# A change to a kernel

A Trainium2 kernel in raw Bass. Each change is traced through the code before it is run; then its result is given, and at the end why.

## The inputs

From the reference program:

~~~python
D_MODEL = 2048
BATCH = 1
SEQ = 256
DEPTH = 1
DEC_BATCH = 8
DEC_SEQ = 4
PAST_LEN = 2048
PAGE_SIZE = 128
MIX_A = D_MODEL // 2
MIX_B = D_MODEL - MIX_A
A_HEAD = 64
A_HEADS = MIX_A // A_HEAD
A_DECAY_RANK = 64
A_ICL_RANK = 64
A_GATE_RANK = 128
A_GN_EPS = A_HEAD * 1e-5
B_HEADS = 4
B_DV = MIX_B // B_HEADS
B_DQK = B_DV // 2
B_CONV = 4
B_CHUNK = 64
PEER_HEADS = 8
PEER_NKEYS = 128
PEER_NEXP = PEER_NKEYS * PEER_NKEYS
PEER_DKEY = 256
PEER_TOPK = 16
PEER_BLOCK = 128
NORM_EPS = 1e-6
A_SHIFT_COLS = 3 * MIX_A + A_DECAY_RANK + A_ICL_RANK + A_GATE_RANK
B_QK_COLS = 2 * B_HEADS * B_DQK
B_REST_COLS = 2 * MIX_B + 2 * B_HEADS
N_IN = A_SHIFT_COLS + B_QK_COLS + B_REST_COLS
A_SPLITS = (MIX_A, 2 * MIX_A, 3 * MIX_A, 3 * MIX_A + A_DECAY_RANK, 3 * MIX_A + A_DECAY_RANK + A_ICL_RANK)
B_SPLITS = (MIX_B, 2 * MIX_B, 2 * MIX_B + B_HEADS)
kernel_name = 'hybrid_rwkv7_mlstm_peer_step'
~~~

The reference program's inputs, by name, type and shape:

~~~text
x_prompt: float32 [1, 256, 2048]
x_sample: float32 [8, 4, 2048]
c_prompt: float32 [1, 2048]
c_sample: float32 [8, 2048]
state_rwkv_shift: float32 [1, 8, 3328]
state_rwkv_wkv: float32 [1, 8, 16, 64, 64]
state_mlstm_conv: float32 [1, 8, 3, 1024]
state_mlstm_C: float32 [1, 8, 4, 128, 256]
state_mlstm_n: float32 [1, 8, 4, 128]
state_mlstm_m: float32 [1, 8, 4]
w_ada: float32 [1, 2048, 12288]
b_ada: float32 [1, 12288]
norm_mix_g: float32 [1, 2048]
w_in: float32 [1, 2048, 6408]
a_mu: float32 [1, 3328]
a_w0: float32 [1, 1024]
a_w2: float32 [1, 64, 1024]
a_a0: float32 [1, 1024]
a_a2: float32 [1, 64, 1024]
a_g2: float32 [1, 128, 1024]
a_kk: float32 [1, 1024]
a_ka: float32 [1, 1024]
a_rk: float32 [1, 16, 64]
a_lnw: float32 [1, 1024]
a_lnb: float32 [1, 1024]
b_conv_w: float32 [1, 4, 1024]
b_conv_b: float32 [1, 1024]
b_ig_bias: float32 [1, 4]
b_fg_bias: float32 [1, 4]
b_norm_g: float32 [1, 1024]
w_out: float32 [1, 2048, 2048]
norm_ffn_g: float32 [1, 2048]
peer_wq: float32 [1, 2048, 2048]
peer_keys: float32 [1, 2, 8, 128, 128]
peer_u: float32 [1, 16384, 2048]
peer_v: float32 [1, 16384, 2048]
w_ada_final: float32 [2048, 4096]
b_ada_final: float32 [4096]
norm_final_g: float32 [2048]
~~~

## The kernel

This version passes the check below. Parts that the changes do not touch are left out, as marked.

~~~python
import math
from contextlib import ExitStack
import numpy as np
import concourse.bass as bass
from concourse import mybir
F32 = mybir.dt.float32
F32R = mybir.dt.float32r
U32 = mybir.dt.uint32
ALU = mybir.AluOpType
ACT = mybir.ActivationFunctionType
AX = mybir.AxisListType
P = 128
D = 2048
# ... lines 14 to 29 left out
PH, NK, TOPK = 8, 128, 16
NEG = -3.0e38
def columns(sizes):
    at, out = 0, {}
# ... lines 34 to 38 left out
LEVELS = 6
# ... lines 40 to 48 left out
RING_SLOTS = 4
# ... lines 50 to 52 left out
M_RING = (M_PRM + PRM_N + 7) // 8 * 8
# ... lines 54 to 63 left out
QUARTER = NK // 4
# ... lines 65 to 67 left out
M_ACTS = M_H2HI + KT * N
# ... lines 69 to 71 left out
M_HOT = M_X1 + KT * N
GATHERED = 80
VN = N - GATHERED
# ... lines 75 to 81 left out
CHUNK = VN // 8
STEPS = GATHERED // 2
M_HL = M_ACTS + QUARTER * (N + VN)
M_PICKS = M_HL + 16 * VN
M_SPREAD = M_H2 + 4 * D
M_SMALL = M_HOT
# ... lines 88 to 96 left out
        at, n = cols[name]
# ... lines 98 to 127 left out
    at, n = CST1["sel"]
# ... lines 129 to 154 left out
def build(nc, T):
    ctx = ExitStack()
    with ctx:
        kept = ctx.enter_context(nc.sbuf_tensor("kept", [P, M_BASE], F32))
        staged = ctx.enter_context(nc.sbuf_tensor("staged", [P, ARENA - M_BASE], F32))
        ps = [ctx.enter_context(nc.psum_tensor(f"bank{i}", [P, 512], F32)) for i in range(8)]
        sems = {}
        def S(name):
            if name not in sems:
                sems[name] = ctx.enter_context(nc.semaphore(name))
            return sems[name]
# ... lines 166 to 172 left out
        def cst0(name, rows=P):
# ... lines 174 to 179 left out
        def aux(name, *dims, rows=P):
            return words(M_AUX + AUX[name][0], *(dims or (AUX[name][1],)), rows=rows)
        def over(v, axis, n):
            v = v.unsqueeze(axis)
            return v.broadcast_to([n if i == axis else d for i, d in enumerate(v.shape)])
# ... lines 185 to 188 left out
        ring = [words(M_RING + i * D, D) for i in range(RING_SLOTS)]
        silc = words(M_SILC, KT, 32)
        adas = words(M_ADAS, D)
# ... lines 192 to 210 left out
        row = {n: words(q2 + j * N, N, rows=BH) for j, n in enumerate(ROWS)}
# ... lines 212 to 214 left out
        mo = words(q3 + MT * NS * 3 + AT * NS, NS, rows=BH)
# ... lines 216 to 233 left out
        assert 2 * DW + 2 * SM <= 4 * ZQS
        kwm, qwm = words(q4, 2, P), words(q4 + 2 * P, NB, SM)
        past = words(q4 + 2 * P + NB * SM, DV)
        assert 2 * P + NB * SM + DV <= 4 * (ZXW + 1)
# ... lines 238 to 245 left out
        assert q10 <= za, (q10, za)
# ... lines 247 to 261 left out
        headed = words(M_AUX, N, rows=64, first=64)
# ... lines 263 to 273 left out
        assert m3 + 2 * MT * CH + MT * NB <= za
# ... lines 275 to 279 left out
        assert 4 * HW + MT * AHD <= KT * N
# ... lines 281 to 289 left out
        assert s0 + 1024 <= m2
# ... lines 291 to 298 left out
        assert M_X1 + X_FRONT * N <= m3
# ... lines 300 to 303 left out
        assert M_ACTS + KT * N <= A_HI and M_SMALL + 1200 + KT * NK <= ARENA
        m4 = M_ACTS + QUARTER * N
# ... lines 306 to 309 left out
        assert m2 + 5 * N + 8 * SM + 2 * NS <= M_X1
# ... lines 311 to 314 left out
        assert A_HI + 2 * KT * AW <= gain2_at
        m_yhi = (m4 + KT * N + 2 * N + KT * NS + SM + 7) // 8 * 8
        assert m_yhi + KT * N <= m2
# ... lines 318 to 321 left out
        assert 4 * GR * NK <= QUARTER * N
# ... lines 323 to 326 left out
        part = words(M_SMALL + 256, 2, PH, TOPK)
# ... lines 328 to 334 left out
        stage = [words(M_VACT + b * GATE_TOKENS * 3 * QUARTER, 3, GATE_TOKENS, QUARTER) for b in range(2)]
        gates_in = [words(M_HOT + b * CHUNK * QUARTER, CHUNK * QUARTER) for b in range(2)]
        gates_dram = nc.dram_tensor("gates_spill", (3, P, N * QUARTER), F32, kind="Internal").ap()
        late_acts = nc.dram_tensor("late_acts", (NK * NK * GATHERED, 1), F32, kind="Internal").ap()
        pick_at = words(M_PICKS, 3, GATHERED).bitcast(U32)
        pick_f = words(M_PICKS + 3 * GATHERED, 2, GATHERED)
        picked_acts = words(M_PICKS + 5 * GATHERED, GATHERED)
        rows_in = [[words(M_H2 + (4 * h + g) * D // 2, D // 2) for g in range(4)] for h in range(2)]
        spread_acts = words(M_SPREAD, 2, 4, SM)
        late_y = words(M_H2, D)
        acts = [words(M_ACTS + b * QUARTER * N, QUARTER, VN) for b in range(2)]
        late = words(M_ACTS + QUARTER * VN, QUARTER, GATHERED)
        acts_spill = nc.dram_tensor("acts_spill", (2, P, QUARTER, VN), F32, kind="Internal").ap()
# ... lines 348 to 354 left out
        assert nc.lookup_mloc(staged).addr == base + 4 * M_BASE
# ... lines 356 to 361 left out
        ring_lo = parts("ring_lo", M_RING, RING_SLOTS, D)
        hi_front = [parts("hi_front0", q5, D), parts("hi_front1", M_ADAS, D)]
        hi_peer = parts("hi_peer", M_HI2, 2, D)
        sel_r = parts("sel_r", m3 + 2 * MT * CH + MT * NB, BH * P)
        inv_hi, inv_lo = parts("inv_hi", M_AUX + AUX["wg"][0], N), parts("inv_lo", M_AUX + AUX["wg"][0] + N, N)
        assert m3 + 2 * MT * CH + MT * NB + BH * P <= za and 2 * N <= KT * 36
        h_hi, h_lo = parts("h_hi", q5 + D, KT, N), parts("h_lo", M_H, KT, N)
        assert q5 + D + KT * N <= za
        early = [words(q5 + D + KT * N + b * D, D) for b in range(2)]
        assert (q5 + D + KT * N) % 8 == 0 and q5 + D + KT * N + 2 * D <= za + MT * N
# ... lines 372 to 374 left out
        hi_out = [parts("hi_out0", za + MT * N, D), parts("hi_out1", M_AUX + AUX["w2"][0], D)]
        assert m_yhi + KT * N <= m2 and za + MT * N + D <= ARENA and D <= 2 * MIX
# ... lines 377 to 388 left out
        n_p = n_q + KT
        SEG = QUARTER
        segments = [("u", 0), ("u", 1), ("u", 2), ("u", 3), ("v", 2), ("v", 3), ("v", 0), ("v", 1)]
        n_end = n_p + len(segments) * SEG
        n_late = n_p + 4 * SEG
        LATE_TILES = 4 * SEG
        V_ORDER = [q for what, q in segments[4:]]
        PASSES, PASS = 4, SEG // 4
        def gathered_after(step):
# ... lines 398 to 414 stand in the diff
        LATE_TURNED_AT = LATE_COPIED_AT + 1
        LATE_ADDED_AT = LATE_TURNED_AT + 2
        LATE_SQUARES_AT = LATE_ADDED_AT - 1
# ... lines 418 to 428 stand in the diff
            eng.wait_ge(landed[n % RING_SLOTS], (i + (n // RING_SLOTS + 1)) * 16)
        def dense_index(n):
            return n - n_z if n < n_ada1 else n - n_wo + 50
        def v_place(m):
            return V_ORDER[m // SEG], m % SEG // PASS, m % PASS
# ... lines 434 to 441 stand in the diff
            return (1, 0) if n_wo <= n < n_q else (0, 1)
        SPLITS = {"h": (4, 5), "y": (8, 1)}
        HI_BASE = {"h": 1, "y": 21, "a": 30, "h2": 51}
        SPLIT_BASE = {"h": 1, "y": 21, "a": 30, "h2": 51}
        YN_POOL = [3, 6, 9, 12, 14]
        YN_ACT = [kt for kt in range(KT) if kt not in YN_POOL]
        LATE_SUMS = range(8, KT - 4)
        def a_count(kt):
            return 1 + 5 * (kt // 4) + kt % 4 + 1
# ... lines 451 to 464 left out
        def head_rows(f, n=8):
            return slice(64 + 32 * (f // 4), 64 + 32 * (f // 4) + n)
        PART = [slice(64 * e, 64 * e + 64) for e in range(2)]
        QUAD = [slice(32 * e, 32 * e + 32) for e in range(4)]
# ... lines 469 to 472 left out
        def t_sums(it, level, q, e):
            last = level == LEVELS - 1
            return (4 * (LEVELS - 2) + 2) * it + 4 * (level - 1) + (q if last else 2 * q + e) + 1
# ... lines 476 to 491 left out
        EARLY_PARTS = 2
        EARLY_BODIES = 4 * EARLY_PARTS
        STATES_LANDED = 16 * BH // 2
        EARLY_LANDED = 16 * 2 * EARLY_BODIES
# ... lines 496 to 500 left out
        def _(sp):
            def load(n, src, i=0, wait=True):
                if wait:
                    sp.wait_ge(used, i * RING_SLOTS + (n - RING_SLOTS + 1))
                sp.dma_start(ring[n % RING_SLOTS], src).then_inc(landed[n % RING_SLOTS], 16)
            def ada(j):
                part = ada_order[j]
                w, at = (T["w_ada"], part * D) if part < 6 else (T["w_adaf"], (part - 6) * D)
                for b in range(4):
                    for q in range(4):
                        n = ada_tile(j, b) + q
                        src = w[q * 512:(q + 1) * 512, at + b * 512:at + (b + 1) * 512]
                        if n >= RING_SLOTS:
                            sp.wait_ge(used, n - RING_SLOTS + 1)
                        sp.dma_start(ring[n % RING_SLOTS].rearrange("p (k c) -> p k c", k=4),
                                     src.rearrange("(k p) c -> p k c", p=P)).then_inc(landed[n % RING_SLOTS], 16)
            def tiles(n, src, count, at=0):
                with sp.Fori(0, count // RING_SLOTS) as i:
                    for j in range(RING_SLOTS):
                        load(n + j, src[bass.ds(i * RING_SLOTS + (at + j), 1)].rearrange("o p c -> (o p) c"), i)
            def load_gates(q, i, chunk):
                slot = chunk % 2
                sp.wait_ge(S("gates_applied"), i * 4 + (8 * (q - 1) + chunk + 1))
                at = bass.ds(i * (4 * CHUNK * QUARTER) + chunk * CHUNK * QUARTER, CHUNK * QUARTER)
                sp.dma_start(gates_in[slot], gates_dram[q - 1][:, at]).then_inc(S(f"gates_in{slot}"), 16)
            def load_z(j, at, i=0):
                src = T["w_in"][at] if isinstance(i, int) else T["w_in"][bass.ds(i * 4 + at, 1)].rearrange("o p c -> (o p) c")
                load(n_z + j, src, i)
            def load_early(q, body, i=0):
                at = G_A * D + body * 512
                cols = slice(at, at + 512) if isinstance(i, int) else bass.ds(i * 512 + at, 512)
                if q >= 2 or body or not isinstance(i, int):
                    sp.wait_ge(S("rows_used"), i * 4 + (4 * body + q - 1))
                sp.dma_start(early[q % 2].rearrange("p (k c) -> p k c", k=4),
                             T["w_ada"][q * 512:(q + 1) * 512, cols].rearrange("(k p) c -> p k c", p=P)
                             ).then_inc(S(f"beside{q % 2}_landed"), 16)
            def load_body(z_j, z_at, body, last=False, i=0):
# ... lines 538 to 541 left out
                if not last:
# ... lines 543 to 552 left out
            for src, dst in ((T["n0"], aux("n0")), (T["m0"], aux("m0", rows=BH)), (T["shift0"], aux("shift")),
# ... lines 554 to 560 left out
            load_body(32, 8, 7, last=True)
# ... lines 562 to 566 left out
            def load_out(j, i):
                load(n_wo + j, T["w_out"][bass.ds(i * RING_SLOTS + j, 1)].rearrange("o p c -> (o p) c"), i)
            with sp.Fori(0, 1) as i:
                for j in range(RING_SLOTS):
# ... lines 571 to 576 left out
            with sp.Fori(1, KT // RING_SLOTS) as i:
                for j in range(RING_SLOTS):
                    load_out(j, i)
            tiles(n_q, T["w_q"], RING_SLOTS)
            sp.wait_ge(used, n_q)
            sp.dma_start(keys, T["keys"]).then_inc(S("side_moved"), 16)
            tiles(n_q + RING_SLOTS, T["w_q"], KT - RING_SLOTS, RING_SLOTS)
            v_dram = T["peer_v"].rearrange("(a b) d -> b a d", b=NK)
            for s, (what, q) in enumerate(segments):
                n0 = n_p + s * SEG
                if what == "u" and q < 2:
                    tiles(n0, T["peer_u"], SEG, q * QUARTER)
                elif what == "u":
# ... lines 590 to 592 left out
                    with sp.Fori(0, 2) as i:
                        for j in range(8):
                            load(n0 + j, T["peer_u"][bass.ds(i * 8 + (q * QUARTER + j), 1)].rearrange("o p c -> (o p) c"),
                                 i * 2)
                            if j % 2 == 1:
                                load_gates(q - 1, i, j // 2)
                    tiles(n0 + SEG // 2, T["peer_u"], SEG // 2, q * QUARTER + SEG // 2)
            def load_acts(q, t):
                own = slice(4 * t, 4 * t + 4)
                sp.dma_start(acts[q][:, own, :], acts_spill[q][:, own, :]).then_inc(S(f"beside{q}_landed"), 16)
            for m in range(LATE_TILES):
                n = n_late + m
                q, at, t = v_place(m)
                src = v_dram[q * QUARTER + 4 * t:q * QUARTER + 4 * t + 4, :, at * 512:(at + 1) * 512]
# ... lines 607 to 614 stand in the diff
                    if at == 1 and m // SEG == 1 + b:
                        if t == 0:
                            sp.wait_ge(S("acts_split"), 2 * SEG * (1 + b))
                        load_acts(b, t)
            for b in range(KT // 2):
                sp.wait_ge(S("y_done_act"), sum(kt < 2 * b + 2 for kt in YN_ACT))
                if any(kt // 2 == b for kt in YN_POOL):
                    sp.wait_ge(S("y_done_pool"), sum(kt < 2 * b + 2 for kt in YN_POOL))
                if b == 2:
# ... lines 624 to 628 left out
        def _(pool):
            for name, count in (("z_free", 2), ("zq_free", 2), ("zx_free", 2), ("out_free", 2), ("q_free", 2),
                                ("hot_done", 3), ("gelu_done", 4), ("gates_copied", 3), ("gates_stored0", 16),
                                ("gates_stored1", 16), ("g_mul", 3), ("x1_squared", 1), ("gates_applied", 2)):
                pool.sem_inc(S(name), count)
            def store_c(h):
                pool.wait_ge(S("upd_used"), (h + 1) * NS)
                pool.dma_start(T["c_s"][h], cring[:, h % 2]).then_inc(S(f"c_stored{h % 2}"), 16)
                pool.dma_start(T["c_p"][h], c_out[:, h % 2]).then_inc(S(f"cp_stored{h % 2}"), 16)
            def lo(n, i=0):
                for at, c in enumerate(half_order(n)):
                    cols = slice(c * D // 2, (c + 1) * D // 2)
# ... lines 641 to 651 stand in the diff
                        lo(n + j, i)
            lo_tiles(n_z, 48)
            for j in range(48, 50):
                lo(n_z + j)
            pool.wait_ge(used, n_z + 50)
            for h in range(BH):
                if h >= 2:
                    pool.wait_ge(S(f"c_stored{h % 2}"), 16)
                pool.dma_start(cring[:, h % 2], T["c0"][h]).then_inc(S(f"rows{h % 2}_landed"), 16)
# ... lines 661 to 674 left out
            for p in range(PAIRS):
# ... lines 676 to 680 left out
                for i in range(LEVELS):
# ... lines 682 to 687 left out
                    if p == 0 and (i == 3 or i == 4):
                        half = slice(4 * (i - 3), 4 * (i - 3) + 4)
# ... lines 690 to 705 left out
            for j in range(2):
                lo(n_wo + j)
            for j in range(2, RING_SLOTS):
                lo(n_wo + j)
            pool.wait_ge(S("wkv_new"), MT)
            pool.dma_start(T["wkv_s"], wkv_s).then_inc(S("wkv_stored"), 16)
            lo_tiles(n_wo + RING_SLOTS, KT - RING_SLOTS)
            pool.wait_ge(S("wkv_stored"), 32)
            lo_tiles(n_q, KT)
# ... lines 715 to 740 stand in the diff
            for at, kt in enumerate(LATE_SUMS):
                pool.wait_ge(S("squares"), 1 + KT + kt + 1)
                if at:
                    pool.wait_ge(S("late_sum"), at)
                pool.tensor_tensor(ysq[:, 0], ysq[:, 0], ysq[:, kt], ALU.add).then_inc(S("late_sum"), 1)
            pool.wait_ge(S("final_step"), 4)
            pool.tensor_tensor(yn[:, :, TP:N], yn[:, :, TP:N], over(xs3, 1, KT), ALU.mult).then_inc(S("final_step"), 1)
            pool.wait_ge(S("final_step"), 5)
            pool.tensor_tensor(samp(yn), samp(yn), over(mods[:, SH_F, :, 1:], 3, TS), ALU.add).then_inc(S("y_done"), 1)
# ... lines 750 to 754 left out
        def _(pe):
# ... lines 756 to 771 left out
            def ada_step(j, quarter, q):
                nth = 4 * j + quarter
                if q == 0 and j:
                    pe.wait_ge(S("ada_copied"), nth - 3 if j == 1 else nth - 1)
# ... lines 776 to 780 left out
                for i in range(4):
                    if j >= 2 + EARLY_PARTS:
                        for half in range(2):
                            mm = matmul(out[QUAD[2 * (i % 2) + half], 0:2 * P], silc[:, 4 * q + i, :],
                                        ring[n % RING_SLOTS][:, i * 512 + half * 256:i * 512 + (half + 1) * 256],
                                        q == 0 and i < 2, q == 3 and i >= 2)
                        continue
                    for g in range(4):
                        mm = matmul(out[32 * g:32 * g + 32, 0:P], silc[:, 4 * q + i, :],
                                    ring[n % RING_SLOTS][:, i * 512 + g * P:i * 512 + (g + 1) * P],
                                    q == i == 0, q == i == 3)
                mm.then_inc(used, 1)
# ... lines 793 to 795 left out
            def early_step(i, q):
                pe.wait_ge(S(f"beside{q % 2}_landed"), i * 32 + 16 * (q // 2 + 1))
# ... lines 798 to 804 left out
                mm.then_inc(S("rows_used"), 1)
            def early_turn(i):
                pe.wait_ge(S("ada_copied"), i + 9)
                at = slice(0, 4 * NS) if isinstance(i, int) else bass.ds(i * (4 * NS), 4 * NS)
                matmul(ps[7][:, at], early_row, cst1("fold")).then_inc(S("ada_turned"), 1)
            def ada_more(count):
                ada_places.append(count)
                for _ in range(min(count, len(pending))):
# ... lines 813 to 818 left out
            def dense(n, hi, lo, i, bank, split=None, middle=None):
                w_hi, w_lo = hi_slot(n), ring_lo[:, n % RING_SLOTS]
                rows = [*range(MT, KT), *range(MT)] if split == "y" else [*range(KT)]
                for kt in range(KT):
                    ka = rows[kt]
                    if kt == 8 and middle == "norm":
                        x1_norm_sum()
                    elif kt == 8 and middle is not None:
                        early_step(i, middle)
                    if kt % 8 == 0:
                        pe.wait_ge(S("lo_ready"), i * 8 + (lo_halves(n) + kt // 8 + 1))
# ... lines 830 to 832 left out
                    elif split == "y":
                        if kt % 8 == 0:
                            pe.wait_ge(S("act_split"), SPLIT_BASE["y"] + (1 if kt == 0 else 1 + MT))
                    elif split and kt % SPLITS[split][0] == 0:
                        pe.wait_ge(S("act_split"), SPLIT_BASE[split] + SPLITS[split][1] * (kt // SPLITS[split][0] + 1))
                    cols = slice(ka * P, (ka + 1) * P)
                    kh = y_at(ka) if split == "y" else ka
                    for e, (w, a, at) in enumerate(((w_hi, hi, kh), (w_hi, lo, ka), (w_lo, hi, kh))):
                        mm = matmul(ps[bank][:, 0:a.shape[2]], w[:, cols], a[:, at, :], kt == 0 and e == 0,
                                    kt == KT - 1 and e == 2)
                mm.then_inc(used, 1)
# ... lines 844 to 856 left out
            for step in range(16):
                ada_step(0, step // 4, step % 4)
                for _ in range((step >= FIRST_SUM_STEP[0]) + (step >= FIRST_SUM_STEP[1])):
                    mm = first_norm_sum(summed)
                    summed = summed + 1
            assert summed == KT
# ... lines 863 to 885 left out
            for j in range(4):
                pe.wait_ge(S("z_free"), j + 1)
                dense(n_z + j, h_hi, h_lo, 0, j % 2, "h", {1: 0, 2: 2}.get(j))
                if j == 0:
                    gate_part(3).then_inc(S("gates_ready"), 1)
                elif j < 3:
                    early_step(0, 2 * j - 1)
            early_turn(0)
            with pe.Fori(1, EARLY_BODIES) as i:
                for j in range(4):
                    pe.wait_ge(S("z_free"), i * 4 + (j + 1))
                    dense(n_z + j, h_hi, h_lo, i, j % 2, "h", {0: 0, 2: 3}.get(j))
# ... lines 898 to 900 left out
            with pe.Fori(0, 12 - EARLY_BODIES) as i:
                for j in range(4):
                    pe.wait_ge(S("z_free"), i * 4 + (4 * EARLY_BODIES + j + 1))
                    dense(n_z + 4 * EARLY_BODIES + j, h_hi, h_lo, i, j % 2, "h")
            def row_spread(u):
                q, h = u // BH, u % BH
                matmul(ps[2 + u % 6][:, 0:N], cst1("sel", BH, P, rows=BH)[:, h, :],
# ... lines 908 to 918 left out
            for h in range(BH):
                mm = matmul(ps[0][:, h * SM:(h + 1) * SM], cst1("sel", BH, P, rows=BH)[:, h, :], row["wi"][:, 0:SM])
# ... lines 921 to 933 left out
            for u, (what, b, g) in enumerate(fills):
                if u >= 4:
                    pe.wait_ge(S("turn_done"), u - 3)
                elif u == 2:
                    pe.wait_ge(S("cols_done"), 1)
                    pe.wait_ge(S("bc_done"), 2 * BH)
                for j in range(4):
                    src = bv[:, 4 * g + j] if what == "v" else qk[:, BH + j]
# ... lines 942 to 960 left out
            for h in range(BH):
                pe.wait_ge(S("s_ready"), h + 1)
                pe.wait_ge(S(f"rows{h % 2}_landed"), 16 * (h // 2 + 1))
# ... lines 964 to 1000 left out
                matmul(ps[4][:, DV + 1:DV + 1 + NB], ktok_s[0:SM, h, :], cst1("seq", rows=SM)).then_inc(S("upd_ready"), 1)
# ... lines 1002 to 1018 left out
            for i, f in enumerate(HEAD_ORDER):
                if i >= 4:
                    pe.wait_ge(S("kk_done"), i - 3)
                matmul(ps[head_bank(f)][:, 0:N], cst1("sel")[head_rows(f), (f % 4) * P:(f % 4 + 1) * P],
                       words(M_AUX, N, rows=8, first=head_rows(f).start)).then_inc(S("head_spread"), 1)
# ... lines 1024 to 1160 left out
            st = slice(TP, N)
# ... lines 1162 to 1241 left out
            def new_states(fi, e, only=None):
                lhsT, rhs = ((Btok_s, SAm), (ktok_s2, vm))[e]
                for hp in range(2) if only is None else (only,):
# ... lines 1245 to 1256 left out
            assert not pending
            ada_turn(7)
            pe.wait_ge(S("y_taken"), CH + 1)
            for f in range(MT):
                if f >= 4:
                    pe.wait_ge(S("centred"), f - 3)
                elif f == 2:
# ... lines 1264 to 1309 left out
            pe.wait_ge(S("side_moved"), 16)
# ... lines 1311 to 1329 left out
            def u_segment(s, q):
                n0 = n_p + s * SEG
                def u_tile(i, j):
                    pe.wait_ge(S("gelu_done"), i * 4 + (q * SEG + j + 1))
                    dense(n0 + j, h2_hi, h2_lo, i, j)
                if q == 1:
                    for j in range(4):
                        u_tile(0, j)
                        if j == 1:
                            pe.wait_ge(S("picks_ready"), 1)
                            for b in range(3):
                                turn_picks(b)
                    pe.wait_ge(S("picks_copied"), 1)
                    with pe.Fori(0, GATE_BODIES) as i:
                        for j in range(4):
                            pe.wait_ge(S("gelu_done"), i * 4 + (q * SEG + 4 + j + 1))
# ... lines 1346 to 1350 left out
                            make_gates(GATE_BODIES, j, GATE_REST[j])
                    with pe.Fori(2 + GATE_BODIES, SEG // 4) as i:
                        for j in range(4):
                            u_tile(i, j)
                else:
                    with pe.Fori(0, SEG // 4) as i:
                        for j in range(4):
                            u_tile(i, j)
            def v_tile(m):
# ... lines 1360 to 1372 stand in the diff
                    cols = slice((e * 4 + dt) * P, (e * 4 + dt + 1) * P)
                    hi_lo, out = act_hl[:, slot, e, :], ps[4 + dt]
                    matmul(out[:, 0:2 * VN], w_hi[:, cols], hi_lo, first and e == 0, False)
                    mm = matmul(out[:, 0:VN], w_lo[:, cols], hi_lo[:, 0:VN], False, last and e == 3)
                    if last and e == 3 and dt < 3:
                        mm.then_inc(S("v_sum"), 1)
                    if (dt, e) == (3, 1):
                        mm.then_inc(S("half_used"), 1)
                mm.then_inc(used, 1)
            def gathered(step):
                j, h = divmod(step, 2)
                if step == 0:
                    pe.wait_ge(S("gelu_done"), 4 * SEG + 4)
                pe.wait_ge(S("picks_ready"), 2 + j)
                pe.wait_ge(S(f"rows{h}_landed"), STATES_LANDED + 64 * (j + 1))
                for c in range(2):
                    for g in range(4):
                        mm = matmul(ps[2 * h + c][QUAD[g], :], spread_acts[:, j % 2, g, :],
                                    rows_in[h][g][:, c * 512:(c + 1) * 512], j == 0, j == GATHERED // 4 - 1)
                mm.then_inc(S("rows_used"), 1)
            def turn_late():
                pe.wait_ge(S("sample_copied"), 3 + 4)
                order = ident.rearrange("p (g r) -> p r g", g=4)[:, 0:GATHERED // 4, :]
                for kt in range(KT):
                    mm = matmul(ps[1 + kt // TURNED][:, kt % TURNED * GATHERED:(kt % TURNED + 1) * GATHERED],
# ... lines 1398 to 1400 left out
            for s, (what, q) in enumerate(segments):
                if what == "u":
                    u_segment(s, q)
            pe.wait_ge(S("gates_copied"), GATE_GROUPS + 3)
            for m in range(LATE_TILES):
                v_tile(m)
                for step in gather_after(m):
                    gathered(step)
# ... lines 1409 to 1421 left out
        def _(act):
# ... lines 1423 to 1430 left out
            def norm_root(roots, c, bank):
                act.wait_ge(S("square_sum"), c)
                root(roots[:, 0, :], ps[bank][:, 0:N], 1.0 / D, eps).then_inc(S("norm_root"), 1)
            def ada_take(j, quarter):
                act.wait_ge(used, ada_tile(j, quarter) + 4)
# ... lines 1436 to 1443 left out
            def ada_more(count):
                assert ada_places[len(ada_steps) - 1] == count
# ... lines 1446 to 1451 left out
            def early_take(i, first):
                act.wait_ge(S("rows_used"), i * 4 + 4 * (first + 1))
                act.wait_ge(S("ada_turned"), i + (first + 5))
                copy(early_row, ps[6][:, 0:P]).then_inc(S("ada_copied"), 1)
            def hi(n, i=0):
                act.wait_ge(landed[n % RING_SLOTS], (i + (n // RING_SLOTS + 1)) * 16)
                if n >= n_z + 2:
                    act.wait_ge(used, i * 4 + (n - 1))
                for c in half_order(n):
                    cols = slice(c * D // 2, (c + 1) * D // 2)
                    copy(hi_slot(n)[:, cols], ring[n % RING_SLOTS][:, cols]).then_inc(S("hi_ready"), 1)
# ... lines 1463 to 1481 left out
            for b in range(4):
# ... lines 1483 to 1487 left out
                kts = slice(4 * b, 4 * b + 4)
# ... lines 1489 to 1501 left out
            with act.Fori(0, 2) as i:
                for j in range(4):
                    act.wait_ge(used, i * 4 + (n_z + j + 1))
# ... lines 1505 to 1508 left out
                    copy(zqs[:, j % 2, :, 0:3],
                         conv0[:, bass.ds(i * 4 + j, 1)].rearrange("p o b t -> p (o b) t")).then_inc(S("zq_full"), 1)
# ... lines 1511 to 1514 left out
            with act.Fori(0, 2) as i:
                for j in range(4):
                    if j == 3:
                        early_take(i, 2)
                    act.wait_ge(used, i * 4 + (n_z + 8 + j + 1))
                    hi(n_z + 8 + j + 2, i)
                    copy(bv[:, bass.ds(i * 4 + j, 1)].rearrange("p o n -> p (o n)"), ps[j % 2][:, 0:N]).then_inc(S("z_free"), 1)
            with act.Fori(0, 2) as i:
                for j in range(4):
                    if j == 3:
                        early_take(i, 4)
                    act.wait_ge(used, i * 4 + (n_z + 16 + j + 1))
                    hi(n_z + 16 + j + 2, i)
                    activate(ymix[:, bass.ds(i * 4 + (MT + j), 1)].rearrange("p o n -> p (o n)"), ps[j % 2][:, 0:N],
# ... lines 1529 to 1539 left out
            def take_z(i, j, n):
                act.wait_ge(used, i * 4 + (n_z + 24 + n + 1))
# ... lines 1542 to 1546 left out
                src = shift0[:, n] if isinstance(i, int) else shift0[:, bass.ds(i * 4 + n, 1)].rearrange("p o b -> p (o b)")
# ... lines 1548 to 1566 left out
            for _ in range(3):
# ... lines 1568 to 1593 left out
            root(headed, ps[5][64:128, 0:N], 1.0, prm("zero", 0, rows=64, first=64)).then_inc(S("head_root"), 1)
# ... lines 1595 to 1701 left out
            root(headed, ps[2][64:128, 0:N], 1.0 / AHD, prm("gneps", 0, rows=64, first=64)).then_inc(S("head_root"), 1)
# ... lines 1703 to 1710 left out
            for m in range(KT):
                act.wait_ge(used, n_wo + m + 1)
# ... lines 1713 to 1725 left out
            for m in range(KT):
                act.wait_ge(used, n_q + m + 1)
# ... lines 1728 to 1740 left out
            def late_hi(m, part):
                n = n_late + m
                if m >= 2:
                    if part == 0:
                        act.wait_ge(S("half_used"), m - 1)
                    else:
                        act.wait_ge(used, n - 1)
                if part == 0:
                    act.wait_ge(landed[n % RING_SLOTS], (n // RING_SLOTS + 1) * 16)
                cols = slice(part * D // 2, (part + 1) * D // 2)
                copy(hi_slot(n)[:, cols], ring[n % RING_SLOTS][:, cols]).then_inc(S("hi_ready"), 1)
                late_acts_hi(m, part)
            def late_acts_hi(m, part):
                if part == 0 and m % SEG == 0:
                    if m < 2 * SEG:
                        act.wait_ge(S("gates_applied"), 8 * V_ORDER[m // SEG] + 2)
                    else:
                        act.wait_ge(S(f"beside{V_ORDER[m // SEG]}_landed"), EARLY_LANDED + 16 * PASS)
                copy(act_hl[:, (n_late + m) % 2, 2 * part:2 * part + 2, 0:VN], acts_part(m, part)).then_inc(S("acts_hi"), 1)
            for s, (what, q) in enumerate(segments[:4]):
                n0 = n_p + s * SEG
                def tile(i, j, begin=False):
                    act.wait_ge(used, i * 4 + (n0 + j + 1))
                    hi(n0 + j + 2, i)
                    if begin:
                        act.wait_ge(S("side_moved"), 16 + 16 * q)
# ... lines 1767 to 1770 left out
                    activate(late[:, at, :].rearrange("p o n -> p (o n)"), ps[j % 4][:, VN:N], ACT.Gelu
                             ).then_inc(S("gelu_done"), 1)
                def spill(b):
                    act.dma_start(acts_spill[b], acts[b]).then_inc(S("aux_moved"), 16)
# ... lines 1775 to 1811 left out
                elif s == 2:
# ... lines 1813 to 1817 left out
                    act.wait_ge(S("gates_applied"), 8 + 2)
# ... lines 1819 to 1833 left out
                act.wait_ge(S("gelu_done"), (q + 1) * SEG + 4)
                act.dma_start(late_acts.rearrange("(a b t) o -> a b (t o)", b=NK, t=GATHERED)[:, q * QUARTER:(q + 1) * QUARTER, :],
                              late).then_inc(S("side_moved"), 16)
            def copy_late():
                act.wait_ge(S("rows_used"), 4 * EARLY_BODIES + STEPS)
# ... lines 1839 to 1866 left out
        def _(dve):
# ... lines 1868 to 1884 left out
            tt(wg_lo, aux("wg", KT, 36), wg_hi.bitcast(F32), ALU.subtract).then_inc(S("act_split"), 1)
# ... lines 1886 to 1894 left out
            for b in range(4):
# ... lines 1896 to 1901 left out
                for kt in range(4 * b, 4 * b + 4):
                    dve.wait_ge(S("act_hi"), HI_BASE["h"] + 5 * b + kt % 4 + 1)
                    stt(out=h_lo[:, kt, 0:TP], in0=hT[:, kt, 0:TP], scalar=mods[:, SH_A, kt, 0:1],
                        in1=h_hi[:, kt, 0:TP].bitcast(F32), op0=ALU.add, op1=ALU.subtract).then_inc(S("act_split"), 1)
# ... lines 1906 to 2080 left out
            tt(lgp, lgp, over(cen[:, 0], 3, L), ALU.subtract).then_inc(S("logs_ready"), 1)
# ... lines 2082 to 2091 left out
            def operand(step, cols):
                if step == 0:
                    tt(ar[:, :, 1, cols], r[:, :, cols], ar[:, :, 1, cols], ALU.mult)
                elif step == 1:
                    tt(B[:, :, cols], B[:, :, cols], kd[:, :, cols], ALU.mult).then_inc(S("ops_ready"), 1)
                else:
                    tt(kd[:, :, cols], k[:, :, cols], kd[:, :, cols], ALU.mult).then_inc(S("ops_ready"), 1)
            for step in range(3):
                dve.wait_ge(S("decays_ready"), min(step + 2, 3))
                operand(step, slice(0, P))
            both, eye = cst1("both"), cst1("eye")
            for p in range(PAIRS):
                for q in range(2):
                    for g in range(4):
                        fh, hp = g // 2, g % 2
                        dve.wait_ge(S("gram_ready"), 8 * p + 4 * q + 2 * fh + 2)
                        tt(G[:, 8 * fh + hp:8 * fh + 8:2, 3 * q:3 * q + 2, :].rearrange("p h e t -> p h (e t)"),
                           ps[g][:, :].rearrange("p (h x) -> p h x", h=4), over(both, 1, 4), ALU.mult).then_inc(S("gram_done"), 1)
# ... lines 2110 to 2181 left out
            tt(y_lo[:, MT:KT], ymix[:, MT:KT], y_hi[:, 0:MT].bitcast(F32), ALU.subtract).then_inc(S("act_split"), 1)
# ... lines 2183 to 2201 left out
            tt(inv_lo[64:128], headed, inv_hi[64:128].bitcast(F32), ALU.subtract).then_inc(S("head_inverse"), 1)
            def low_part(i):
                f = HEAD_ORDER[i]
                dve.wait_ge(S("act_hi"), HI_BASE["y"] + 1 + i + 1)
                tt(y_lo[:, f], ps[GATE_BANKS[i % 2]][:, 0:N], y_hi[:, y_at(f)].bitcast(F32), ALU.subtract
# ... lines 2207 to 2238 left out
            def a_low(kt):
                dve.wait_ge(S("act_hi"), HI_BASE["a"] + a_count(kt))
                stt(out=a_lo[:, kt, 0:TP], in0=x1[:, kt, 0:TP], scalar=gain2[:, kt, 0:1],
                    in1=a_hi[:, kt, 0:TP].bitcast(F32), op0=ALU.mult, op1=ALU.subtract).then_inc(S("act_split"), 1)
            def a_low_samples(b):
                kts = slice(4 * b, 4 * b + 4)
                dve.wait_ge(S("act_hi"), HI_BASE["a"] + a_sample_count(b))
                tt(a_lo[:, kts, TP:N], sample_rows[:, b % 2], a_hi[:, kts, TP:N].bitcast(F32), ALU.subtract
                   ).then_inc(S("act_split"), 1)
            for m in range(KT):
# ... lines 2249 to 2253 left out
                dve.wait_ge(used, n_wo + m + 1)
# ... lines 2255 to 2257 left out
                if m == 1:
                    dve.wait_ge(S("act_hi"), HI_BASE["a"] + 1)
                    tt(a_lo[:, :, N:N + NS], mods[:, SH_C], a_hi[:, :, N:N + NS].bitcast(F32), ALU.subtract)
                    tt(a_lo[:, :, N + NS], mods[:, SH_C, :, 0], a_hi[:, :, N + NS].bitcast(F32), ALU.subtract
# ... lines 2262 to 2277 left out
            def q_out(m):
                q, sh = ps[m % 2], shift_q[:, m % 2]
                dve.wait_ge(used, n_q + m + 1)
# ... lines 2281 to 2285 left out
            def h2_low(kt):
                dve.wait_ge(S("act_hi"), HI_BASE["h2"] + h2_count(kt))
                stt(out=h2_lo[:, kt, 0:TP], in0=h2[:, kt, 0:TP], scalar=mods[:, SH_C, kt, 0:1],
                    in1=h2_hi[:, kt, 0:TP].bitcast(F32), op0=ALU.add, op1=ALU.subtract).then_inc(S("act_split"), 1)
            for m in range(KT):
# ... lines 2291 to 2298 left out
                if m == H2_SAMPLES_AT + 1:
                    dve.wait_ge(S("act_hi"), HI_BASE["h2"] + H2_SAMPLES_AT + 1)
                    tt(h2_lo[:, :, TP:N], h2[:, :, TP:N], h2_hi[:, :, TP:N].bitcast(F32), ALU.subtract
# ... lines 2302 to 2305 left out
            for b in range(3):
                w = P if b < 2 else SM
                R = slice(0, w)
# ... lines 2309 to 2331 left out
                pu = part.bitcast(U32)
# ... lines 2333 to 2336 left out
                tt(best[R, b], best[R, b], over(psum8[R, b, 1], 2, TOPK), ALU.subtract)
# ... lines 2338 to 2347 left out
            for b in range(3):
                R = slice(0, P if b < 2 else SM)
# ... lines 2350 to 2352 left out
            ins.then_inc(S("picks_ready"), 1)
# ... lines 2354 to 2358 left out
            ins.then_inc(S("picks_copied"), 1)
            dve.wait_ge(S("picks_copied"), 1)
            def hot_rows(i, j, e):
                token = i * (4 * GATE_TOKENS) + (j * GATE_TOKENS + e * HOT_TOKENS)
                dve.wait_ge(S("hot_done"), i * 12 + (3 * j + e + 1))
                for t in range(HOT_TOKENS):
                    def at(row):
                        return pickT[:, row, bass.ds(token + t, 1)]
                    ts(hot1[:, e, t, :], ps[7][:, 0:NK], at(0), at(2), ALU.is_equal, ALU.mult)
                i2 = pickT[:, 1, bass.ds(token, HOT_TOKENS)]
                tt(hot2[:, e], over(ps[7][:, 0:NK], 1, HOT_TOKENS), over(i2, 2, NK), ALU.is_equal).then_inc(S("hot_ready"), 1)
            def first_quarter(i, j, groups=3):
                for e in range(groups):
                    dve.wait_ge(S("hot_done"), i * 12 + (3 * j + e + 4))
                    a = acts[0][:, :, bass.ds(i * (4 * GATE_TOKENS) + (j * GATE_TOKENS + e * HOT_TOKENS), HOT_TOKENS)]
                    tt(a, ps[4 + e][:, 0:HOT_TOKENS * NK].rearrange("p (t q k) -> p q k t", q=4, k=QUARTER)[:, 0], a,
                       ALU.mult).then_inc(S("g_mul"), 1)
            def make_hots(i, j, groups=3, own=3):
                first_quarter(i, j, own)
                for e in range(groups):
                    hot_rows(i, j + 1, e)
            def apply_gates(q, i, slot):
                dve.wait_ge(S(f"gates_in{slot}"), i * 16 + 16 * (4 * (q - 1) + 1))
                a = acts[q % 2][:, :, bass.ds(i * (2 * CHUNK) + slot * CHUNK, CHUNK)]
                tt(a, a, gates_in[slot].rearrange("p (t k) -> p k t", k=QUARTER), ALU.mult).then_inc(S("gates_applied"), 1)
            def split_acts(m, part):
                n = n_late + m
# ... lines 2386 to 2392 stand in the diff
            def index_rows():
                own = slice(VN, N)
                link(stt(out=pick_f[:, 0], in0=pickT[:, 0, own], scalar=float(NK), in1=pickT[:, 1, own], op0=ALU.mult,
                         op1=ALU.add))
                link(ts(pick_f[:, 1], pick_f[:, 0], 2.0, None, ALU.mult))
                link(dve.tensor_copy(pick_at[:, 0], pick_f[:, 1]))
                link(ts(pick_f[:, 1], pick_f[:, 1], 1.0, None, ALU.add))
                dve.tensor_copy(pick_at[:, 1], pick_f[:, 1])
                link(stt(out=pick_f[:, 0], in0=pick_f[:, 0], scalar=float(GATHERED), in1=iota[:, 0:GATHERED], op0=ALU.mult,
                         op1=ALU.add))
                dve.tensor_copy(pick_at[:, 2], pick_f[:, 0]).then_inc(S("picks_copied"), 1)
            def spread_picks(j):
                dve.wait_ge(S("side_done"), 16 + 64 * (j + 1))
                if j >= 2:
                    dve.wait_ge(S("rows_used"), 4 * EARLY_BODIES + 2 * (j - 2) + 2)
                    link(dve.memset(spread_acts[:, j % 2, :, j - 2], 0.0))
                t = slice(4 * j, 4 * j + 4)
                tt(spread_acts[:, j % 2, :, j], picked_acts[:, t], pickT[:, 2, VN + 4 * j:VN + 4 * j + 4], ALU.mult
                   ).then_inc(S("picks_ready"), 1)
            def add_late():
                dve.wait_ge(S("yt_sum"), 2)
                for b in range(3):
                    kts = slice(TURNED * b, min(TURNED * b + TURNED, KT))
                    y = ps[1 + b][:, 0:(kts.stop - kts.start) * GATHERED].rearrange("p (k t) -> p k t", t=GATHERED)
# ... lines 2417 to 2421 left out
            def late_work(m):
                for j in range(GATHERED // 4):
                    if m == max(8, gathered_after(2 * j) + 1):
# ... lines 2425 to 2427 left out
                for kt in SUM_PLACES.get(m, ()):
# ... lines 2429 to 2431 left out
            def take_pass(p):
                for dt in range(4):
# ... lines 2434 to 2438 left out
                    else:
                        dve.wait_ge(used, n_late + PASS * (p + 1))
# ... lines 2441 to 2447 left out
            for s, (what, q) in enumerate(segments[:4]):
                if s == 1:
# ... lines 2450 to 2452 left out
                    dve.wait_ge(S("gelu_done"), SEG + 4)
# ... lines 2454 to 2464 left out
                elif q >= 2:
                    dve.wait_ge(S("gelu_done"), q * SEG + 4)
                    with dve.Fori(0, 4) as i:
                        for slot in range(2):
                            apply_gates(q - 1, i, slot)
            for m in range(LATE_TILES):
                if m >= 2 * SEG and m % SEG == 0:
                    dve.wait_ge(S(f"beside{V_ORDER[m // SEG]}_landed"), EARLY_LANDED + 16 * PASS)
                for side in range(2):
                    split_acts(m, side)
                if m == 1:
# ... lines 2476 to 2483 stand in the diff
            dve.sem_inc(S("final_step"), 1)
            take_pass(LATE_TILES // PASS - 1)
            dve.wait_ge(S("out_taken"), 64)
            yns = samp(yn)
            tt(yns, samp(xo), over(gain3[:, :, 1:], 3, TS), ALU.mult).then_inc(S("final_step"), 1)
            dve.wait_ge(S("norm_root"), 3)
            dve.reciprocal(ps[3][:, 0:N], rms3[:, 0, :]).then_inc(S("final_step"), 1)
            dve.wait_ge(S("final_step"), 3)
            dve.tensor_copy(xs3, ps[3][:, TP:N]).then_inc(S("final_step"), 1)
# ... lines 2493 to 2499 left out
def tiled(w):
    c = w.shape[1] // P
    return np.ascontiguousarray(w.reshape(KT, P, c, P).transpose(2, 1, 0, 3)).reshape(c, P, D)
# ... lines 2503 to 2505 left out
def kernel(x_prompt, x_sample, c_prompt, c_sample, state_rwkv_shift, state_rwkv_wkv, state_mlstm_conv,
# ... lines 2507 to 2517 left out
        at, n = PRM[name]
# ... lines 2519 to 2524 left out
    at = PRM["gatebias"][0]
# ... lines 2526 to 2537 left out
    x = np.concatenate([A(x_prompt)[0], A(x_sample).reshape(SM, D)])
    c = np.concatenate([A(c_prompt), A(c_sample)])
    u = A(peer_u)[0].reshape(NK, NK, KT, P)
    ins = {
# ... lines 2542 to 2544 left out
        "peer_u": np.ascontiguousarray(u.transpose(1, 3, 2, 0)).reshape(NK, P, D), "peer_v": A(peer_v)[0],
# ... lines 2546 to 2564 left out
    y = o["y"].transpose(2, 1, 0).reshape(N, D)
# ... lines 2566 to 2570 left out
    out = (y[:TP].reshape(1, TP, D), y[TP:].reshape(NB, TS, D),
# ... lines 2572 to 2575 left out
~~~

## The check

Each version is built for the chip and then run in the instruction-level simulator with its race detector on. The run must end, and the outputs must be finite and agree with the reference within bounds. A version can fail by a data race, a semaphore race, a deadlock, NaN or inf, wrong values, a read of memory that it has not written, or a refusal by the build. The simulator fills memory that was never written with NaN and refuses most reads of bytes that still belong to an earlier tile. The race detector takes semaphore waits and drains, with what follows from them, as order. Queue order serves between TensorE's matmuls and transposes, except in the row-tile case below; on another engine it does not order a compute instruction's write after an earlier compute instruction's read, whatever the distance. It also counts as data races, when nothing orders them, two engines on one PSUM bank and 32-partition quadrant, reads included; two matmuls from different row tiles of one tiling mode into one bank and quadrant; and two Pool instructions in which different Q7 cores both read or both write the same 16 partitions, the cores being counted from each operand's start partition. A wait on an engine's compute instruction covers its earlier compute instructions. Most reads of SBUF or PSUM bytes last written under another tensor's name are refused, padding included.

## Change 1, to the kernel above

~~~diff
--- before.py
+++ after.py
@@ -398,17 +398,6 @@
             return 9 + step * (LATE_TILES - 19) // (STEPS - 1)
         def gather_after(m):
             return [step for step in range(STEPS) if gathered_after(step) == m]
-        def acts_begun(m):
-            first = {6: range(4)}.get(m, ())
-            return [*first] + [4 * j + i for j in range(1, GATHERED // 4) for i in range(4)
-                               if m == gathered_after(2 * j - 2) + 1 + i]
-        def gathers_begun(m):
-            if 2 <= m <= 4:
-                return [(i // 4, i % 4) for i in range(3 * (m - 2), min(3 * (m - 1), 8))]
-            at = [(step, m - gathered_after(step)) for step in range(STEPS - 2) if 0 < m - gathered_after(step) <= 2]
-            return [(step + 2, g) for step, nth in at for g in range(2 * nth - 2, 2 * nth)]
-        assert sorted(x for m in range(LATE_TILES) for x in gathers_begun(m)) == [(g, i) for g in range(STEPS) for i in range(4)]
-        assert [t for m in range(LATE_TILES) for t in acts_begun(m)] == [*range(GATHERED)]
         TURNED = 6
         assert TURNED * GATHERED <= 512
         LATE_COPIED_AT = gathered_after(STEPS - 1)
@@ -418,11 +407,8 @@
         SUM_PLACES = {LATE_SQUARES_AT + 4: (1, 2), LATE_SQUARES_AT + 5: (3, 4), LATE_SQUARES_AT + 6: (5,),
                       LATE_SQUARES_AT + 7: (6, 7)}
         assert LATE_SQUARES_AT + 7 == LATE_TILES - 1
-        LO_FRONT = 640
         def lo_halves(n):
-            seg = min(max(n - n_p, 0) // SEG, len(segments) - 1)
-            before = 2 * dense_index(min(n, n_p)) + sum(2 * SEG if what == "u" else SEG for what, _ in segments[:seg])
-            return before if n <= n_p else before + (n - n_p - seg * SEG) * (2 if segments[seg][0] == "u" else 1)
+            return 2 * dense_index(n)
         landed = [S(f"slot{i}_landed") for i in range(RING_SLOTS)]
         used = S("weights_used")
         def arrived(eng, n, i=0):
@@ -434,8 +420,6 @@
         def acts_part(m, part):
             q, _, t = v_place(m)
             return acts[q % 2][:, 4 * t + 2 * part:4 * t + 2 * part + 2, :]
-        def gates3_at(m):
-            return (m - 2) // 3 if m % 3 == 2 and m < 24 else None
         def hi_slot(n):
             return hi_front[n % 2] if n < n_ada1 else hi_out[n % 2] if n < n_q else hi_peer[:, n % 2]
         def half_order(n):
@@ -607,8 +591,8 @@
                 sp.wait_ge(used, n - RING_SLOTS + 1)
                 sp.dma_start(ring[n % RING_SLOTS].rearrange("p (b d) -> p b d", b=4),
                              src.rearrange("b a d -> a b d")).then_inc(landed[n % RING_SLOTS], 16)
-                if gates3_at(m + 2) is not None:
-                    load_gates(3, 0, gates3_at(m + 2))
+                if m < 8:
+                    load_gates(3, 0, m)
                 if m == SEG:
                     sp.wait_ge(S("aux_moved"), AUX_MOVED + 32)
                 for b in range(2):
@@ -641,11 +625,6 @@
                     pool.wait_ge(S("hi_ready"), i * 8 + (2 * dense_index(n) + at + 1))
                     pool.tensor_tensor(ring_lo[:, n % RING_SLOTS, cols], ring[n % RING_SLOTS][:, cols],
                                        hi_slot(n)[:, cols].bitcast(F32), ALU.subtract).then_inc(S("lo_ready"), 1)
-            def lo_front(n):
-                cols = slice(0, LO_FRONT)
-                pool.wait_ge(S("hi_ready"), 2 * dense_index(n) + 1)
-                pool.tensor_tensor(ring_lo[:, n % RING_SLOTS, cols], ring[n % RING_SLOTS][:, cols],
-                                   hi_slot(n)[:, cols].bitcast(F32), ALU.subtract).then_inc(S("lo_ready"), 1)
             def lo_tiles(n, count):
                 with pool.Fori(0, count // RING_SLOTS) as i:
                     for j in range(RING_SLOTS):
@@ -715,26 +694,33 @@
             for s in range(4):
                 lo_tiles(n_p + s * SEG, SEG)
             v_halves = T["peer_v"].rearrange("e (h d) -> (e h) d", h=2)
-            for m in range(LATE_TILES):
-                lo_front(n_late + m)
-                if m == 2:
-                    pool.wait_ge(S("picks_copied"), 2)
-                    pool.wait_ge(used, n_late)
-                elif m == 6:
-                    pool.wait_ge(S("side_moved"), 16 + 64)
-                for t in acts_begun(m):
-                    if t % 4 == 0 and t:
-                        pool.wait_ge(S("picks_ready"), 1 + t // 4)
+            def gather_row(step, g):
+                t, h = 4 * (step // 2) + g, step % 2
+                if step >= 2:
+                    pool.wait_ge(S("rows_used"), 4 * EARLY_BODIES + step - 1)
+                pool.indirect_dma_start(rows_in[h][g], None, v_halves,
+                                        bass.IndirectOffsetOnAxis(ap=pick_at[:, h, t:t + 1], axis=0)
+                                        ).then_inc(S(f"rows{h}_landed"), 16)
+            pool.wait_ge(S("picks_copied"), 2)
+            pool.wait_ge(used, n_late)
+            for chunk in range(8):
+                gather_row(chunk // 4, chunk % 4)
+                pool.wait_ge(S(f"gates_in{chunk % 2}"), 16 * (8 + chunk // 2 + 1))
+                a = acts[1][:, :, chunk * CHUNK:(chunk + 1) * CHUNK]
+                pool.tensor_tensor(a, a, gates_in[chunk % 2].rearrange("p (t k) -> p k t", k=QUARTER), ALU.mult
+                                   ).then_inc(S("gates_applied"), 1)
+            pool.wait_ge(S("side_moved"), 16 + 64)
+            for j in range(GATHERED // 4):
+                if j:
+                    pool.wait_ge(S("picks_ready"), 1 + j)
+                for t in range(4 * j, 4 * j + 4):
                     pool.indirect_dma_start(picked_acts[:, t:t + 1], None, late_acts,
                                             bass.IndirectOffsetOnAxis(ap=pick_at[:, 2, t:t + 1], axis=0)
                                             ).then_inc(S("side_done"), 16)
-                for step, g in gathers_begun(m):
-                    t, h = 4 * (step // 2) + g, step % 2
-                    if step >= 2:
-                        pool.wait_ge(S("rows_used"), 4 * EARLY_BODIES + step - 1)
-                    pool.indirect_dma_start(rows_in[h][g], None, v_halves,
-                                            bass.IndirectOffsetOnAxis(ap=pick_at[:, h, t:t + 1], axis=0)
-                                            ).then_inc(S(f"rows{h}_landed"), 16)
+                if j:
+                    for step in (2 * j, 2 * j + 1):
+                        for g in range(4):
+                            gather_row(step, g)
             for slot in range(2):
                 pool.wait_ge(S(f"c_stored{slot}"), 32)
             pool.wait_ge(S("final_step"), 1)
@@ -1360,13 +1346,11 @@
                 n = n_late + m
                 w_hi, w_lo, slot = hi_slot(n), ring_lo[:, n % RING_SLOTS], n % 2
                 first, last = m % PASS == 0, m % PASS == PASS - 1
-                both = first or last
-                turns = [(dt, e) for dt in range(4) for e in range(4)] if both else \
+                turns = [(dt, e) for dt in range(4) for e in range(4)] if last else \
                     [(dt, e) for e in range(4) for dt in range(4)]
-                pe.wait_ge(S("lo_ready"), lo_halves(n) + 1)
-                pe.wait_ge(S("acts_split"), 2 * m + (2 if both else 1))
+                pe.wait_ge(S("acts_split"), 2 * m + (2 if last else 1))
                 for dt, e in turns:
-                    if not both and (dt, e) == (0, 2):
+                    if not last and (dt, e) == (0, 2):
                         pe.wait_ge(S("acts_split"), 2 * m + 2)
                     if first and e == 0 and m:
                         pe.wait_ge(S("out_taken"), 4 * (m // PASS - 1) + dt + 1)
@@ -2386,7 +2370,7 @@
                 lo, hi = (act_hl[:, n % 2, 2 * part:2 * part + 2, c * VN:(c + 1) * VN] for c in (1, 0))
                 dve.wait_ge(S("acts_hi"), 2 * m + part + 1)
                 tt(lo, acts_part(m, part), hi.bitcast(F32), ALU.subtract)
-                cols = slice(LO_FRONT, D // 2) if part == 0 else slice(D // 2, D)
+                cols = slice(part * D // 2, (part + 1) * D // 2)
                 dve.wait_ge(S("hi_ready"), 2 * dense_index(n) + part + 1)
                 tt(ring_lo[:, n % RING_SLOTS, cols], ring[n % RING_SLOTS][:, cols], hi_slot(n)[:, cols].bitcast(F32),
                    ALU.subtract).then_inc(S("acts_split"), 1)
@@ -2476,8 +2460,6 @@
                     dve.wait_ge(S("gelu_done"), 4 * SEG + 4)
                     link(dve.memset(spread_acts, 0.0))
                 late_work(m)
-                if gates3_at(m) is not None:
-                    apply_gates(3, gates3_at(m) // 2, gates3_at(m) % 2)
                 if m and m % PASS == 0:
                     take_pass(m // PASS - 1)
             link(stt(out=gain3, in0=mods[:, SC_F], scalar=1.0, in1=over(prm("gfin"), 2, NS), op0=ALU.add, op1=ALU.mult))
~~~

### Trace

1. Hunks in order.
   - Helpers: `acts_begun`, `gathers_begun`, `gates3_at` and `LO_FRONT` go. `lo_halves` becomes `2 * dense_index(n)`.
   - SP: `load_gates(3, 0, m)` is issued for m = 0..7, touching `gates_in0/1` and `gates_applied`.
   - Pool: `lo_front` is removed. The per-tile loop becomes eight quarter-3 gate chunks on `acts[1]`, then activation and row gathers (`rows_in`, `picked_acts`, `side_done`).
   - PE `v_tile`: the `lo_ready` wait goes, and `both` becomes `last`.
   - DVE: `split_acts` covers columns 0:1024 in part 0, and the quarter-3 `apply_gates` call goes.

2. Does `lo_halves` still give the right counts for the u tiles? Before, n = n_p + 5 gave 2*dense_index(n_p) + 10. Now dense_index(n_p + 5) = n_p + 5 - n_wo + 50, doubled, which is the same number. The v tiles no longer use it, so the counts agree.

3. Does `v_tile` read any unwritten low part? Column block (e*4+dt)*128 for e = 0, 1 is 0..1023, and for e = 2, 3 is 1024..2047. `split_acts(m, 0)` now writes 0:1024 and gives acts_split 2m+1; part 1 writes the rest and gives 2m+2.
   - A non-last tile waits for 2m+1 at its start and for 2m+2 at (0, 2). The e-major order reaches e = 2 there first.
   - A last tile (m = 15, with PASS = 8 taken from SEG//4) waits for 2m+2 = 32 at once.
   - Every column has its writer behind `pe.wait_ge(S("acts_split"), ...)`.

4. Does a first tile now in e-major order hang on `out_taken`? For m = 8, dt = 0..3 at e = 0 wait for `out_taken` 1..4. DVE makes `split_acts(8, 0/1)`, then `late_work(8)`, then `take_pass(0)`. The splits need ACT's `late_hi(8, ...)`, which waits for half_used 7 and used n-1, both about tile 6. No cycle is visible there. `half_used` is raised at (3, 1), after every e ≤ 1 pair in either order.

5. Could DVE overwrite a `ring_lo` slot still being read? Tile m reuses tile m-4's slot. ACT's copy for part 0 waits for half_used m-1, a matmul of tile m-2. TensorE matmuls complete in program order, per the Trainium skill's TensorE page, so tile m-4 is over. DVE then waits for `hi_ready`, which closes the question for m ≥ 4.

6. Gate loads: N = 288 and VN = 208, so CHUNK = 26 and eight chunks cover 208 columns. SP waits for `gates_applied` 17+m. Pool seeds 2 and DVE gives 16 for quarters 1 and 2. Pool waits for `gates_in` at 16*(9 + chunk//2), i.e. 144 for chunks 0 and 1 and 192 for 6 and 7. Those equal the old `apply_gates` values 16*(4*2+1+i). Slots and slices agree.

7. What orders Pool's reads of `acts[1]` after ACT has written them? Chunk 0 reads `acts[1][:, :, 0:26]`, all 32 quarter rows, and writes them back. Quarter 3 is filled by segment 3 of ACT's u loop, one row per tile. For each tile, `tile` does `act.wait_ge(used, i * 4 + (n0 + j + 1))`, then `hi(n0 + j + 2, i)`, then the Gelu, ending in a `gelu_done` increment.
   - The old application sat on DVE at m = 2 or later, behind `dve.wait_ge(S("gelu_done"), 4 * SEG + 4)` at m = 1. With a seed of 4, that means all 128 tiles were gelu'd.
   - The new Pool code has three waits before chunk 0: `picks_copied` 2, `used` n_late and `gates_in0` 144. None is `gelu_done`.

8. Do those three waits imply the Gelus by some chain?
   - `used` n_late comes from the matmul of u tile 127. Before that tile PE waits for gelu_done 3*32 + 28 + 3 + 1 = 128, which with the seed is 124 Gelus, tiles 0..123. The Gelu of tile 127 itself waits for the same `used` n_late, so it starts no earlier than Pool's release.
   - `gates_in0` 144 is the DMA behind SP's `used` n_late-3 and `gates_applied` 17. The latter is DVE's fifteenth application, on quarter 2, started behind gelu_done 3*SEG+4. It says nothing of segment 3's last rows.
   - Pool's own last `lo` tile waits for `hi_ready` of tile 127, which ACT makes while handling tile 125, ahead of that tile's Gelu. That covers at most tile 124.
   - Its call site is left out, but `index_rows` itself has no `gelu_done` wait, so it is likely not the gelu fence. Its call site is left out, but its old Pool wait stood after `lo_front(n_late + 2)`, so it was not the gelu fence.
   - `side_moved` 16+64 would cover the Gelus: ACT issues quarter 3's DMA after `gelu_done` (q+1)*SEG+4. In the new code this wait stands after the chunk loop.

   So the Gelus of tiles 125 to 127, writing rows 29..31 of `acts[1]`, have no printed order against Pool's read-modify-write of the same rows. The suspicion stands.

9. Can the two really coincide? `used` n_late releases ACT and Pool together. Pool issues one gather and, if `gates_in0` has landed, starts multiplying. Later semaphore waits do not repair an unordered pair of accesses in the race detector.

10. A second question is `gates_applied` with two incrementing engines. Pool's chunk 0 can raise it after SP saw 17, i.e. 15 DVE applications. The value 18, awaited by ACT at m = 0 and by SP for chunk 1, could then be met by 15 DVE increments plus Pool's first. DVE's sixteenth is not tied to Pool by a printed line. This is a possible semaphore race, but its increment follows Pool's access of step 7.

11. Gathers: chunks 0..7 issue `gather_row` for steps 0 and 1, four each; j ≥ 1 issues steps 2j and 2j+1 after `rows_used` step-1. For step 2 that is 4*EARLY_BODIES + 1, i.e. gathered step 0 is done. `picks_ready` 1+j is given by `spread_picks(j-1)`, which needs only the activation gathers of j-1. No cycle shows.

12. Weighing: indices, counts and low parts hold. The Pool multiplication of `acts[1]` has lost the `gelu_done` fence that DVE had, so ACT's last Gelu writes and Pool's accesses are unordered on every schedule. That precedes the shared-semaphore concern of step 10. The forecast is a data race on the quarter-3 activations.

Verdict before the run: it fails with a data race (chance of passing: 9 in 100).

### Result

The version failed with a data race.

~~~text
RaceCondition: Single-core race (core 0)
READ(staged) without proper synchronization with prior op WRITE(staged) which is Activation instruction #1197, but this READ is only synchronized with Activation instructions through #1196.
Prior Instruction I-17304 : ACT Activation out=[dt.float32@staged_set+28560:[[43168, 128], [1, 208]]] in=[dt.float32@bank1_set:[[512, 128], [1, 208]], 0, 1, 0] func=ActivationFunctionType.Gelu 
Current Instruction I-1812 :  PL TensorTensor wait:S[gates_in0]>=144 out=[dt.float32@staged_set+22528:[[43168, 128], [208, 32], [1, 26]]] in=[dt.float32@staged_set+22528:[[43168, 128], [208, 32], [1, 26]], dt.float32@staged_set+39768:[[43168, 128], [1, 32], [32, 26]]] op=AluOpType.mult  update:S[gates_applied]++1
~~~

## Trying a fix

Steps 7 and 8 found this: Pool's `gates_in0` 144 multiply reads `acts[1]` from 22528, while Activation #1197 writes 28560, row (28560-22528)/208 = 29, tile 125. Pool must await every Gelu before its chunks; it is also made to await `gates_applied` 18, for step 10's shared count.

~~~diff
--- before.py
+++ after.py
@@ -704,4 +704,6 @@
             pool.wait_ge(S("picks_copied"), 2)
             pool.wait_ge(used, n_late)
+            pool.wait_ge(S("gelu_done"), 4 * SEG + 4)
+            pool.wait_ge(S("gates_applied"), 8 * 2 + 2)
             for chunk in range(8):
                 gather_row(chunk // 4, chunk % 4)
~~~

Count 132 is the seed 4 plus 128 tiles, so all Gelus precede Pool's first chunk; none of them needs this part of Pool. Count 18 is the seed 2 plus DVE's 16, so Pool's increments follow those that ACT and SP count. Neither wait closes a visible cycle. What remains is a fault in left-out lines around `picks_copied`, `late_work` or the moved gathers, hidden by the first race. Chance of passing: 82 in 100.

The patched version passed the check.

The run confirms that the race is gone and the patched version ends; it was not run on a chip. `gelu_done` 132 cures the fault. The need of the `gates_applied` 18 wait is unproven. The forecast's "Pool's increments follow those that ACT and SP count" holds up to 18; SP's 19 to 24 and ACT's 26 count Pool's own. Chunk 0's gather now waits too; both waits could follow it.

## Why change 1 failed

A wait on an engine's compute instruction covers that engine's earlier compute instructions and nothing later, so a wait met before the last Gelus gives them no order, as the check's own rules have it.

Before the change the multiplication stood on DVE, where `dve.wait_ge(S("gelu_done"), 4 * SEG + 4)` at m = 1 came ahead of it.

A chip could be harmed too (not run): the Trainium skill's architecture page calls unsynchronised access to the same memory a real hazard. Pool could multiply old bytes, or the Gelu could land after the gate and leave it unapplied.

The trace in hindsight. The forecast before the run was right, by the right cause. Step 8 decided it. The ACT line that writes `acts[1]` is left out; the message supplies it.

Step 11 is false where `spread_picks(j-1)` "needs only the activation gathers of j-1": from index 2 on it also waits for `rows_used` 4*EARLY_BODIES + 2*(index - 2) + 2. No cycle came of it, since the patched version ran to the end.

Step 10's doubt about `gates_applied` was not settled by the first run. The first run stopped at the data race, and the patched version orders DVE's sixteenth increment before Pool's first by its own wait. Whether left-out lines gave that order already is not shown.

To carry over. When work on a buffer moves to another engine, list the waits its old engine had passed before it, including those in unrelated branches, and check that the new engine is ordered, by a wait of its own or through a chain of waits, after the buffer's last writer, not only after the matmul that feeds that writer.
